# A change to a kernel

A Trainium2 kernel in Tile for eight cores. Each change is traced through the code before it is run; then its result is given, and at the end why.

## The reference

~~~python
import jax, jax.numpy as jnp
from jax import lax
import numpy as np
D_MODEL = 1024
BATCH = 1
SEQ = 512
DEPTH = 2
N_MIXERS = 2
N_HEADS = 16
HEAD_DIM = D_MODEL // N_HEADS
ATTN_WIDTH = N_HEADS * HEAD_DIM
Q_BLOCK = 128
POOL_WINDOWS = (2, 4, 8, 16)
N_POOL_GROUPS = len(POOL_WINDOWS)
POOL_GROUP_DIM = D_MODEL // N_POOL_GROUPS
D_FF = ((8 * D_MODEL // 3 + 255) // 256) * 256
N_ATTN_LAYERS = (DEPTH + 1) // 2
N_POOL_LAYERS = DEPTH // 2
EPS = 1e-6
kernel_name = "stickbreak_pool_interleaved_trunk"
def rmsnorm(x, g):
    xf = x.astype(jnp.float32)
    y = xf * lax.rsqrt(jnp.mean(xf * xf, axis=-1, keepdims=True) + EPS)
    return (y * g.astype(jnp.float32)).astype(x.dtype)
def stick_breaking_attention(h, w_qkv, q_gain, k_gain, w_o):
    B, S, _ = h.shape
    qkv = jnp.einsum('bsd,de->bse', h, w_qkv).reshape(B, S, 3, N_HEADS, HEAD_DIM)
    q = rmsnorm(qkv[:, :, 0], q_gain).transpose(0, 2, 1, 3)
    k = rmsnorm(qkv[:, :, 1], k_gain).transpose(0, 2, 1, 3)
    v = qkv[:, :, 2].transpose(0, 2, 1, 3)
    scale = HEAD_DIM ** -0.5
    n_blocks = S // Q_BLOCK
    q_blocks = q.reshape(B, N_HEADS, n_blocks, Q_BLOCK, HEAD_DIM).transpose(2, 0, 1, 3, 4)
    key_pos = jnp.arange(S)
    def one_block(args):
        q_blk, blk_idx = args
        q_pos = blk_idx * Q_BLOCK + jnp.arange(Q_BLOCK)
        z = jnp.einsum('bhqd,bhkd->bhqk', q_blk, k).astype(jnp.float32) * scale
        mask = key_pos[None, :] < q_pos[:, None]
        log_1m = jnp.where(mask, jax.nn.log_sigmoid(-z), 0.0)
        tail = lax.cumsum(log_1m, axis=3, reverse=True) - log_1m
        a = jnp.where(mask, jnp.exp(jax.nn.log_sigmoid(z) + tail), 0.0)
        return jnp.einsum('bhqk,bhkd->bhqd', a.astype(v.dtype), v)
    o = lax.map(one_block, (q_blocks, jnp.arange(n_blocks)))
    o = o.transpose(1, 3, 0, 2, 4).reshape(B, S, ATTN_WIDTH)
    return jnp.einsum('bse,ed->bsd', o, w_o)
def multiscale_pool_mixer(h, w_grp, scale):
    B, S, D = h.shape
    hf = h.astype(jnp.float32).reshape(B, S, N_POOL_GROUPS, POOL_GROUP_DIM)
    csum = jnp.cumsum(hf, axis=1)
    pos = jnp.arange(S)
    pooled = []
    for g, w in enumerate(POOL_WINDOWS):
        cg = csum[:, :, g]
        lagged = jnp.pad(cg, ((0, 0), (w, 0), (0, 0)))[:, :S]
        count = jnp.minimum(pos + 1, w).astype(jnp.float32)[None, :, None]
        pooled.append((cg - lagged) / count - hf[:, :, g])
    p = jnp.stack(pooled, axis=2).astype(h.dtype)
    y = jnp.einsum('bsgc,gce->bsge', p, w_grp).reshape(B, S, D)
    return y * scale
def swiglu_ffn(h, w_gu, w_down):
    gu = jnp.einsum('bsd,df->bsf', h, w_gu)
    gate, up = gu[..., :D_FF], gu[..., D_FF:]
    return jnp.einsum('bsf,fd->bsd', jax.nn.silu(gate) * up, w_down)
def setup_float32(seed: int = 0) -> dict:
    key = jax.random.key(0)
    ks = jax.random.split(key, 12)
    f32 = jnp.float32
    x = jax.random.normal(ks[0], (BATCH, SEQ, D_MODEL), f32)
    mix_norm = 1.0 + 0.02 * jax.random.normal(ks[1], (DEPTH, D_MODEL), f32)
    ffn_norm = 1.0 + 0.02 * jax.random.normal(ks[2], (DEPTH, D_MODEL), f32)
    attn_w_qkv = jax.random.normal(ks[3], (N_ATTN_LAYERS, D_MODEL, 3 * ATTN_WIDTH), f32) * D_MODEL ** -0.5
    attn_q_norm = 1.0 + 0.02 * jax.random.normal(ks[4], (N_ATTN_LAYERS, HEAD_DIM), f32)
    attn_k_norm = 1.0 + 0.02 * jax.random.normal(ks[5], (N_ATTN_LAYERS, HEAD_DIM), f32)
    attn_w_o = jax.random.normal(ks[6], (N_ATTN_LAYERS, ATTN_WIDTH, D_MODEL), f32) * ATTN_WIDTH ** -0.5
    pool_w = jax.random.normal(ks[7], (N_POOL_LAYERS, N_POOL_GROUPS, POOL_GROUP_DIM, POOL_GROUP_DIM), f32) * POOL_GROUP_DIM ** -0.5
    pool_scale = 1.0 + 0.02 * jax.random.normal(ks[8], (N_POOL_LAYERS, D_MODEL), f32)
    ffn_w_gu = jax.random.normal(ks[9], (DEPTH, D_MODEL, 2 * D_FF), f32) * D_MODEL ** -0.5
    ffn_w_down = jax.random.normal(ks[10], (DEPTH, D_FF, D_MODEL), f32) * D_FF ** -0.5
    return {"x": x, "mix_norm": mix_norm, "ffn_norm": ffn_norm,
            "attn_w_qkv": attn_w_qkv, "attn_q_norm": attn_q_norm, "attn_k_norm": attn_k_norm,
            "attn_w_o": attn_w_o, "pool_w": pool_w, "pool_scale": pool_scale,
            "ffn_w_gu": ffn_w_gu, "ffn_w_down": ffn_w_down}
def reference_float32(x, mix_norm, ffn_norm, attn_w_qkv, attn_q_norm, attn_k_norm, attn_w_o,
              pool_w, pool_scale, ffn_w_gu, ffn_w_down):
    for i in range(DEPTH):
        j = i // N_MIXERS
        h = rmsnorm(x, mix_norm[i])
        if i % N_MIXERS == 0:
            x = x + stick_breaking_attention(h, attn_w_qkv[j], attn_q_norm[j], attn_k_norm[j], attn_w_o[j])
        else:
            x = x + multiscale_pool_mixer(h, pool_w[j], pool_scale[j])
        h = rmsnorm(x, ffn_norm[i])
        x = x + swiglu_ffn(h, ffn_w_gu[i], ffn_w_down[i])
    return x
_drawn_inputs = setup_float32
def setup_float32(seed=0):
    import zlib
    import numpy as np
    out = dict(_drawn_inputs(seed))
    spreads = {}
    factors = {'mix_norm': 2.856,
     'ffn_norm': 3.239,
     'attn_q_norm': 8.0,
     'attn_k_norm': 8.0,
     'pool_scale': 5.133}
    for name, (base, spread) in spreads.items():
        noise = np.random.default_rng([zlib.crc32(name.encode()), seed]).standard_normal(out[name].shape)
        drawn = base * np.exp(spread * noise) if base else spread * noise
        out[name] = __import__('jax').numpy.asarray(drawn.astype(out[name].dtype))
    for name, factor in factors.items():
        out[name] = (out[name] * factor).astype(out[name].dtype)
    return out
def setup_inputs():
    return {k: jnp.asarray(v).astype(jnp.bfloat16) for k, v in setup_float32(0).items()}
def reference(**inputs):
    out = reference_float32(**{k: v.astype(jnp.float32) for k, v in inputs.items()})
    return jax.tree.map(lambda v: v.astype(jnp.bfloat16), out)
~~~

## The kernel

This version passes the check below. Parts that the changes do not touch are left out, as marked.

~~~python
import numpy as np
import ml_dtypes
from concourse import mybir, bass
BF = mybir.dt.bfloat16
F16 = mybir.dt.float16
F32 = mybir.dt.float32
ALU = mybir.AluOpType
AF = mybir.ActivationFunctionType
GROUPS = [list(range(8))]
P = 128
D = 1024
S = 512
NC_ = 8
H = 2
T = S // H
OWN = T // NC_
HALO = 16
NB = OWN // 16
PW = OWN + HALO
FF = 2816
FC = FF // NC_
FT = [(0, 128), (128, 128), (256, 96)]
EPS = 1e-6
I32 = mybir.dt.int32
RSQRT_MAGIC = 0x5F3759DF
RS_LEAD = -5.0 / 16.0
WINDOWS = (2, 4, 8, 16)
PIECES = [(0, 256), (256, 512), (512, 768), (768, 896), (896, 1024)]
def input_shard_spec():
    core = ("core_a", "core_b", "hbm")
    return {
        "attn_w_o": (None, core, None),
        "ffn_w_down": (None, core, None),
    }
def _bf_consts():
    ident = np.eye(128, dtype=np.float32)
    k = np.arange(128)
    upper = (k[:, None] > k[None, :]).astype(np.float32)
    block = ((k[:, None] // 64) == (k[None, :] // 64)).astype(np.float32) / 64.0
    masks = [(k[:, None] < (64 * h + np.arange(64))[None, :]).astype(np.float32) for h in range(2)]
    sel = (k[:, None] % 16 == np.arange(16)[None, :]).astype(np.float32)
    return np.concatenate([ident, upper, block, *masks, sel], axis=1)
def _late_consts():
    k = np.arange(128)
    mod32 = (k[:, None] % 32 == np.arange(32)[None, :]).astype(np.float32)
    sels = []
    for b in range(2):
        m = np.zeros((128, 128), np.float32)
        m[:, 16 * b:16 * b + 16] = k[:, None] % 16 == np.arange(16)[None, :]
        sels.append(m)
    return np.concatenate([mod32, *sels], axis=1)
def _core_tables():
    out = np.zeros((NC_, 4, OWN, H, 2, 4, PW), np.float32)
    for c in range(NC_):
        for h in range(H):
            k = h * T + c * OWN + np.arange(OWN)
            t = h * T + c * OWN + np.arange(PW)
            for i in range(8):
                w = WINDOWS[i // 2]
                d = t[None, :] - k[:, None]
                m = ((d >= 0) & (d < w)) / np.minimum(t + 1, w)[None, :] - (d == 0)
                out[c, i % 4, :, h, i // 4, i % 4] = RS_LEAD * m
    return out.reshape(NC_ * 4 * OWN, -1)
def kernel(tc, ins, outs):
    nc = tc.nc
    x = ins["x"]
    cst_np = _bf_consts()
    W = cst_np.shape[1]
    cst_d = nc.inline_tensor(cst_np.astype(ml_dtypes.bfloat16), name="cst_bf")
    tab_np = _core_tables()
    TW = tab_np.shape[1]
    tab_d = nc.inline_tensor(tab_np.astype(ml_dtypes.bfloat16), name="core_tab")
    cst2_np = _late_consts()
    cst2_d = nc.inline_tensor(cst2_np.astype(ml_dtypes.bfloat16), name="cst2_bf")
    ENG = mybir.EngineType
    with (
        tc.sbuf_pool(name="sb", bufs=1) as sb,
        tc.sbuf_pool(name="wk", bufs=2) as wk,
        tc.psum_pool(name="ps", bufs=1) as ps,
        tc.manual_schedule(engines={ENG.PE, ENG.Activation, ENG.DVE}),
    ):
        x_sb = wk.tile([P, 4, D], BF, name="x_sb", tag="big")
        def load_x(eng, b):
            eng.dma_start(out=x_sb[:, b, :], in_=x[0, b * 128:(b + 1) * 128, :])
        wraw = wk.tile([P, 8, 384], BF, name="wraw", tag="big")
        wqkv = sb.tile([P, 8, 384], F16, name="wqkv")
        wsrc = ins["attn_w_qkv"][0].rearrange("(c p) e -> p c e", p=P)
        def load_w(i):
            nc.sync.dma_start(out=wraw[:, :, i * 128:(i + 1) * 128], in_=wsrc[:, :, bass.ds(pid * 128 + i * 1024, 128)])
        cst = sb.tile([P, W], BF, name="cst")
        nc.scalar.dma_start(out=cst[:, 0:128], in_=cst_d[:, 0:128])
        load_x(nc.sync, 0)
        mixn = sb.tile([16, P], BF, name="mixn")
        nc.scalar.dma_start(out=mixn[:], in_=ins["mix_norm"][:, :].rearrange("l (c p) -> (l c) p", p=P))
        load_x(nc.scalar, 1)
        pid = nc.sync.partition_id()
        load_w(1)
        load_x(nc.sync, 2)
        load_x(nc.sync, 3)
        load_w(0)
        nc.sync.dma_start(out=cst[:, 128:W], in_=cst_d[:, 128:W])
        load_w(2)
        ident = cst[:, 0:128]
        upper = cst[:, 128:256]
        blk64 = cst[:, 256:384]
        msk = [cst[:, 384 + 64 * h:448 + 64 * h] for h in range(2)]
        sel = cst[:, 512:528]
        prm = sb.tile([44, P], BF, name="prm")
        for r, name in ((32, "attn_q_norm"), (33, "attn_k_norm")):
            nc.gpsimd.dma_start(out=prm[r:r + 1, :].rearrange("o (i d) -> o i d", i=2), in_=ins[name][:, :].unsqueeze(1).broadcast_to([1, 2, 64]))
        nc.gpsimd.dma_start(out=prm[16:32, :], in_=ins["ffn_norm"][:, :].rearrange("l (c p) -> (l c) p", p=P))
        nc.gpsimd.memset(prm[0:16, :], 0.0)
        nc.scalar.preload_act_table_set("natural_log_exp_and_others")
        xres = [sb.tile([P, D], BF, name=f"xres{h}") for h in range(H)]
        wo = sb.tile([P, D], BF, name="wo")
        nc.sync.dma_start(out=wo[:], in_=ins["attn_w_o"][0])
        wgu = [sb.tile([P, 8, 2 * FC], BF, name=f"wgu{l}") for l in range(2)]
        wdn = [sb.tile([P, 3, D], BF, name=f"wdn{l}") for l in range(2)]
        wp_raw = wk.tile([P, 8, 256], BF, name="wp_raw", tag="big")
        wp = sb.tile([P, 8, 256], F16, name="wp")
        psc = sb.tile([P, D], BF, name="psc")
        def ffn_pieces(l):
            src = ins["ffn_w_gu"][l].rearrange("(c p) f -> p c f", p=P)
            res = []
            for g in range(2):
                for q in range(2):
                    res.append((wgu[l][:, 4 * q:4 * q + 4, g * FC:(g + 1) * FC], src[:, 4 * q:4 * q + 4, bass.ds(pid * FC + g * FF, FC)]))
            res.append((wdn[l][:, 0:2, :], ins["ffn_w_down"][l, 0:256, :].rearrange("(k p) d -> p k d", p=P)))
            res.append((wdn[l][0:96, 2, :], ins["ffn_w_down"][l, 256:352, :]))
            return res
        ones = sb.tile([P, S], BF, name="ones")
        nc.vector.memset(ones[:], 1.0)
        oned = sb.tile([P, P], BF, name="oned")
        nc.vector.memset(oned[:], 1.0 / D)
        eps_hi = float(np.float32(EPS / P).astype(ml_dtypes.bfloat16))
        eps_lo = float(np.float32(EPS / P - eps_hi).astype(ml_dtypes.bfloat16))
        epst = [sb.tile([P, P], BF, name=f"epst{i}") for i in range(2)]
        for t, v in zip(epst, (eps_hi, eps_lo)):
            nc.vector.memset(t[:], v)
        xr_bank = [ps.tile([P, 512], F32, name=f"xr{h}") for h in range(H)]
        xr = [t[:, 0:8 * OWN].rearrange("p (c t) -> p c t", c=8) for t in xr_bank]
        def keep_clock(n, start=False):
            for i in range(2 * n):
                nc.tensor.matmul(xr_bank[1][:, 256:512], lhsT=ones[:, 0:128], rhs=ones[:, 0:256], start=start and i == 0, stop=True, skip_group_check=True)
        keep_clock(5, True)
        def rsqrt_act(out, in_, bias=0.0):
            nc.scalar.activation(out, in_, AF.Ln, bias=bias)
            return nc.scalar.activation(out, out, AF.Exp, scale=-0.5)
        ss = sb.tile([P, 4], F32, name="ss")
        xT = sb.tile([P, 8, S], BF, name="xT")
        def square(b):
            junk = wk.tile([P, D], BF, name="junk", bufs=1)
            nc.scalar.activation(junk[:], x_sb[:, b, :], AF.Square, accum_out=ss[:, b:b + 1])
        def turn(b):
            t_ps = ps.tile([P, 8, P], BF, name="t_ps", tag="mm", bufs=6)
            for c in range(8):
                nc.tensor.transpose(t_ps[:, c, :], x_sb[:, b, c * 128:(c + 1) * 128], ident)
            dst = xT[:, :, b * 128:(b + 1) * 128]
            nc.vector.tensor_copy(dst, t_ps[:])
        square(0)
        turn(0)
        prm_ps = ps.tile([P, 64], BF, name="prm_ps", tag="mm", bufs=6)
        nc.tensor.transpose(prm_ps[:, 0:16], mixn[:], ident[0:16, 0:16])
        prc = sb.tile([P, 34], F32, name="prc")
        nc.vector.tensor_copy(prc[:, 0:16], prm_ps[:, 0:16])
        pid_t = nc.tensor.partition_id()
        gmix = [prc[:, 8 * l:8 * l + 8] for l in range(2)]
        gsc = sb.tile([P, 32], F32, name="gsc")
        gmix1s = gsc[:, 8:16]
        gffns = [gsc[:, 16 + 8 * l:24 + 8 * l] for l in range(2)]
        qg = prc[:, 32:33]
        kg = sb.tile([P, 2], F32, name="kg")
        nc.vector.memset(kg[:], 0.0)
        def scale_act(i, chunks):
            for c in chunks:
                cs = slice(i * 128, (i + 1) * 128)
                nc.scalar.activation(wqkv[:, c, cs], wraw[:, c, cs], AF.Copy, scale=gmix[0][:, c:c + 1])
        def scale_w(eng, i, chunks=range(8)):
            for c in chunks:
                cs = slice(i * 128, (i + 1) * 128)
                eng.tensor_scalar(wqkv[:, c, cs], wraw[:, c, cs], gmix[0][:, c:c + 1], None, op0=ALU.mult)
        ms = sb.tile([P, 4], F32, name="ms")
        rx = sb.tile([P, 4], F32, name="rx")
        epsb = sb.tile([P, 4, P], BF, name="epsb")
        qT = [sb.tile([P, 4, 64], F16, name=f"qT{h}") for h in range(H)]
        kT = [sb.tile([P, S], F16, name=f"kT{hd}") for hd in range(2)]
        sqk = wk.tile([P, S], BF, name="sqk", bufs=1)
        sqq = [wk.tile([P, T], BF, name="sqq") for h in range(H)]
        rk = wk.tile([P, S], F32, name="rk", bufs=1)
        rq = [wk.tile([P, T], F32, name="rq") for h in range(H)]
        pk = ps.tile([P, S], F32, name="pk", tag="mm", bufs=6)
        pqa = ps.tile([P, T], F32, name="pqa", tag="mm", bufs=6)
        pq = [pqa[:], xr_bank[1][:, 0:T]]
        xTh = xT.rearrange("p c (b h q) -> p c b h q", b=4, h=2)
        def proj_k(lo, hi, cs=range(8)):
            for c in cs:
                nc.tensor.matmul(pk[:, lo:hi], lhsT=wqkv[:, c, 128:256], rhs=xT[:, c, lo:hi], start=c == 0 and lo == 0, stop=c == 7, skip_group_check=True)
        def proj_q(h, cs):
            for c in cs:
                nc.tensor.matmul(pq[h], lhsT=wqkv[:, c, 0:128], rhs=xTh[:, c, :, h, :], start=c == 0, stop=c == 7, skip_group_check=True)
        def mean_eps(pm, w, o):
            for b in range(4):
                nc.tensor.matmul(pm[:, b * w:(b + 1) * w], lhsT=epsb[:, b, :], rhs=ident[:, o:o + w], start=b == 0, stop=False, skip_group_check=True)
        def mean_sq(pm, sq):
            nc.tensor.matmul(pm[:], lhsT=blk64, rhs=sq[:], start=False, stop=True, skip_group_check=True)
        scale_w(nc.gpsimd, 1, range(6, 8))
        scale_w(nc.vector, 1, range(0, 2))
        square(1)
        turn(1)
        scale_w(nc.vector, 1, range(2, 6))
        for h in range(H):
            nc.gpsimd.memset(xres[h][:], 0.0)
        x3b = sb.tile([P, 8, P], BF, name="x3b")
        nc.gpsimd.memset(x3b[:], 0.0)
        for o, i_ in ffn_pieces(0):
            nc.sync.dma_start(out=o, in_=i_)
        for h in range(H):
            nc.sync.dma_start(out=xres[h][0:OWN, :], in_=x[0, bass.ds(pid * OWN + h * T, OWN), :])
        nc.sync.dma_start(out=wp_raw[:], in_=ins["pool_w"][0].rearrange("g (k p) e -> p (g k) e", p=P))
        nc.sync.dma_start(out=psc[:], in_=ins["pool_scale"][:, :].broadcast_to([P, D]))
        tab = sb.tile([P, TW], BF, name="tab")
        nc.sync.dma_start(out=tab[:], in_=tab_d[bass.ds(pid * P, P), :])
        cst2 = sb.tile([P, 288], BF, name="cst2")
        nc.sync.dma_start(out=cst2[:], in_=cst2_d[:, :])
        mod32 = cst2[:, 0:32]
        sel128 = [cst2[:, 32 + 128 * b:160 + 128 * b] for b in range(2)]
        later = ffn_pieces(1)
        def load_later(inst):
            o, i_ = later.pop(0)
            dma = nc.sync.dma_start(out=o, in_=i_)
            tc.add_manual_dep(dma.ins, inst.ins.name, mybir.DependencyInfo(mybir.DependencyClass.Sync, mybir.DependencyReason.DATA), reason="keep the queues free")
        keep_clock(1)
        turn(2)
        square(2)
        proj_k(0, 256, range(0, 4))
        turn(3)
        square(3)
        proj_k(0, 256, range(4, 8))
        proj_k(256, 384)
        nc.tensor.transpose(prm_ps[:, 16:50], prm[0:34, :], ident[0:34, 0:34])
        proj_k(384, 512)
        nc.vector.tensor_copy(prc[:, 16:34], prm_ps[:, 32:50])
        nc.vector.tensor_scalar(ms[:], ss[:], 1.0 / D, EPS, op0=ALU.mult, op1=ALU.add)
        for hd in range(2):
            r = slice(64 * hd, 64 * hd + 64)
            nc.vector.tensor_scalar(kg[r, hd:hd + 1], prc[r, 33:34], 0.125, None, op0=ALU.mult)
        nc.vector.tensor_scalar(epsb[:], ms[:].unsqueeze(2).broadcast_to([P, 4, P]), EPS, None, op0=ALU.mult)
        scale_w(nc.vector, 0, range(3, 8))
        scale_act(0, range(3))
        nc.scalar.activation(sqk[:], pk[:], AF.Square)
        rsqrt_act(rx[:], ms[:])
        scale_w(nc.gpsimd, 2)
        nc.gpsimd.tensor_scalar(gsc[:], prc[:, 0:32], RS_LEAD, None, op0=ALU.mult)
        pmk = ps.tile([P, S], F32, name="pmk", tag="mm", bufs=6)
        proj_q(0, range(0, 3))
        mean_eps(pmk, P, 0)
        mean_sq(pmk, sqk)
        proj_q(0, range(3, 8))
        nc.scalar.activation(rk[:], pmk[:], AF.Ln)
        nc.scalar.activation(sqq[0][:], pq[0], AF.Square)
        nc.scalar.activation(rk[:], rk[:], AF.Exp, scale=-0.5)
        pmq = ps.tile([P, T], F32, name="pmq", tag="mm", bufs=6)
        mean_eps(pmq, 64, 0)
        proj_q(1, range(0, 4))
        mean_sq(pmq, sqq[0])
        proj_q(1, range(4, 8))
        rsqrt_act(rq[0][:], pmq[:])
        nc.scalar.preload_act_table_set("softplus")
        def put_q(h):
            nc.vector.scalar_tensor_tensor(qT[h].rearrange("p b q -> p (b q)"), pq[h], qg, rq[h][:], op0=ALU.mult, op1=ALU.mult)
        def put_k(hd):
            nc.vector.scalar_tensor_tensor(kT[hd][:], pk[:], kg[:, hd:hd + 1], rk[:], op0=ALU.mult, op1=ALU.mult)
        put_k(0)
        put_q(0)
        put_k(1)
        raw = sb.tile([P, T], F32, name="qraw")
        nc.vector.tensor_copy(raw[:], pq[1])
        pq[1] = raw[:]
        def q_b():
            pmq = ps.tile([P, T], F32, name="pmq", tag="mm", bufs=6)
            mean_eps(pmq, 64, 64)
            mean_sq(pmq, sqq[1])
            return pmq
        def proj_v():
            pv = ps.tile([P, 4, 128], F32, name="pv", tag="mm", bufs=6)
            for b in range(4):
                for c in range(8):
                    nc.tensor.matmul(pv[:, b, :], lhsT=xT[:, c, b * 128:(b + 1) * 128], rhs=wqkv[:, c, 256:384],
                                     start=b == 0 and c == 0, stop=b == 3 and c == 7, skip_group_check=True)
            return pv
        v_sb = sb.tile([P, 4, 128], BF, name="v_sb")
        def evac_v(pv):
            for b in range(4):
                nc.vector.tensor_scalar(v_sb[:, b, :], pv[:, b, :], rx[:, b:b + 1], None, op0=ALU.mult)
        recv = [[sb.tile([P, NB, D], BF, name=f"recv{e}{h}") for h in range(H)] for e in range(3)]
        hall = [[sb.tile([P, NB, NC_, 16, 8], BF, name=f"hall{e}{h}") for h in range(H)] for e in range(2)]
        rall = [[sb.tile([P, NC_, 16, NB], F32, name=f"rall{e}{h}") for h in range(H)] for e in range(2)]
        pall = [sb.tile([P, 1 + NC_, 8, HALO], BF, name=f"pall{h}") for h in range(H)]
        nc.vector.memset(pall[0][:, 0], 0.0)
        oall = [sb.tile([P, 8, 256], BF, name="oall0"), sb.tile([P, 2, D], BF, name="oall1")]
        shared = [t[:] for e in recv for t in e] + [t[:] for e in hall + rall for t in e] + [t[:] for t in oall] + [t[:, 1:] for t in pall]
        with tc.collective(replica_groups=GROUPS, shared_outs=shared, sems=23 * H) as cc:
            sem = iter(cc.sems)
            def exchange(out, in_, **kw):
                s = next(sem)
                inc = cc.remote_dma_broadcast_einops(out, in_, remote_sem=s, **kw)
                cc.wait_inc(s, inc, acquire=[out])
# ... lines 308 to 312 left out
            def due(t):
                return sum(call(t) for call in duties)
            def scatter(e, h, b, src, lo=0, hi=D):
                exchange(recv[e][h][:, b, lo:hi], src[:, lo:hi], rearrange="R (S j) c -> S (R j) c", sizes=dict(S=8))
                arrival[e, h, b] = clock[0] + 2.2 + 0.55 * (hi - lo) / D
            def evac(i, out, in_, scale=1.0):
                if i % 2:
                    nc.scalar.activation(out, in_, AF.Copy, scale=scale)
                elif isinstance(scale, float):
                    nc.vector.tensor_copy(out, in_)
                else:
                    nc.vector.tensor_scalar(out, in_, scale, None, op0=ALU.mult)
            def block_cols(t, k, rows, b):
                return t[0:rows, k, 128 * b:128 * b + 128]
            OFF = [0, 256, 448, 576]
            NQ = [256, 192, 128, 64]
            def mask(t, h):
                for o, st in ((0, 256), (448, 128)):
                    v = t[:, o:o + 64 + st].rearrange("p (i q) -> p i q", q=64)[:, ::st // 64, :]
                    nc.vector.tensor_tensor(v, v, msk[h].unsqueeze(1).broadcast_to([P, 2, 64]), op=ALU.mult)
            class Att:
                pass
            def att_z(h):
                t = Att()
                t.a = wk.tile([P, 2, 640], BF, name="a_sb")
                t.sp = wk.tile([P, 2, 640], BF, name="sp")
                t.z = []
                for hd in range(2):
                    z0 = ps.tile([P, 448], F32, name="z0", tag="mm", bufs=6)
                    z1 = ps.tile([P, 192], F32, name="z1", tag="mm", bufs=6)
                    t.z.append((z0[:], z1[:]))
                    for i in range(4):
                        zt, o = (z0, OFF[i]) if i < 2 else (z1, OFF[i] - 448)
                        nc.tensor.matmul(zt[:, o:o + NQ[i]], lhsT=kT[hd][:, i * 128:(i + 1) * 128], rhs=qT[h][:, i:4, :],
                                         start=i % 2 == 0, stop=i % 2 == 1, skip_group_check=True)
                return t
            def att_sp(t, h, hd, masked=True):
                for zt, o, w in ((t.z[hd][0], 0, 448), (t.z[hd][1], 448, 192)):
                    nc.scalar.activation(t.sp[:, hd, o:o + w], zt, AF.Softplus)
                if masked:
                    mask(t.sp[:, hd], h)
            def att_spn(t, hd):
                for zt in t.z[hd]:
                    nc.scalar.activation(zt, zt, AF.Softplus, scale=-1.0)
            def exp_table():
                nc.scalar.preload_act_table_set("natural_log_exp_and_others")
            def att_tail(t, hd):
                for i in range(4):
                    zt, o = (t.z[hd][0], OFF[i]) if i < 2 else (t.z[hd][1], OFF[i] - 448)
                    nc.tensor.matmul(zt[:, o:o + NQ[i]], lhsT=upper, rhs=t.sp[:, hd, OFF[i]:OFF[i] + NQ[i]],
                                     start=False, stop=i == 3, skip_group_check=True)
                    for k in range(i + 1, 4):
                        nc.tensor.matmul(zt[:, o + NQ[i] - NQ[k]:o + NQ[i]], lhsT=ones[:, 0:128], rhs=t.sp[:, hd, OFF[k]:OFF[k] + NQ[k]],
                                         start=False, stop=k == 3, skip_group_check=True)
            def att_exp(t, h, hd):
                nc.scalar.activation(t.a[:, hd, 0:448], t.z[hd][0], AF.Exp, scale=-1.0)
                nc.scalar.activation(t.a[:, hd, 448:640], t.z[hd][1], AF.Exp, scale=-1.0)
                mask(t.a[:, hd], h)
            def att_av(t, h):
                po = ps.tile([P, 256], F32, name="po", tag="mm", bufs=6)
                for hd in range(2):
                    for i in range(4):
                        nc.tensor.matmul(po[64 * hd:64 * hd + 64, 256 - NQ[i]:256], lhsT=v_sb[:, i, 64 * hd:64 * hd + 64],
                                         rhs=t.a[:, hd, OFF[i]:OFF[i] + NQ[i]], start=i == 0, stop=i == 3, skip_group_check=True)
                ot = sb.tile([P, 1, T], BF, name=f"oT{h}")
                pov = po.rearrange("p (k s b j) -> p b s j k", k=4, s=8, b=2)
                for b in range(NB):
                    dst = block_cols(ot, 0, P, b).rearrange("p (s j k) -> p s j k", s=8, j=4)
                    nc.vector.tensor_copy(dst, pov[:, b])
                return ot
            def attn_out(h, ot, b, engs, split=False):
                part = wk.tile([P, D], BF, name="part", bufs=4)
                for c in range(2):
                    cs = slice(c * 512, (c + 1) * 512)
                    pd = ps.tile([P, 512], F32, name="pd", tag="mm", bufs=6)
                    nc.tensor.matmul(pd[:], lhsT=block_cols(ot, 0, P, b), rhs=wo[:, cs], start=True, stop=True)
                    evac(engs[c], part[:, cs], pd[:])
                    if split:
                        scatter(0, h, b, part, cs.start, cs.stop)
                if not split:
                    scatter(0, h, b, part)
            def start_residual(h):
                for c in range(8):
                    nc.tensor.matmul(xr[h][:, c, :], lhsT=xres[h][:, c * 128:(c + 1) * 128], rhs=ident[:, 0:OWN],
                                     start=c == 0, stop=False, skip_group_check=True)
            def fold(e, h, b):
                for c in range(8):
                    nc.tensor.matmul(xr[h][:, c, 16 * b:16 * b + 16], lhsT=recv[e][h][:, b, c * 128:(c + 1) * 128], rhs=sel,
                                     start=False, stop=False, skip_group_check=True)
            def mean_square(h, sq, w, slot):
                pm = xr_bank[h][:, 8 * OWN + slot:8 * OWN + slot + w]
                for t in epst:
                    nc.tensor.matmul(pm, lhsT=t[:], rhs=ones[:, 0:w], start=False, stop=False, skip_group_check=True)
                for c in range(8):
                    nc.tensor.matmul(pm, lhsT=oned[:], rhs=sq[:, c, :].rearrange("p (b j) -> p j b", b=NB), start=False, stop=c == 7, skip_group_check=True)
                return pm
            def rsqrt_dve(y, pm):
                rows, w = y.shape
                t, e_ = (wk.tile([rows, w], F32, name=f"{n}{w}") for n in ("t", "e"))
# ... lines 412 to 414 left out
                if w == 1:
                    steps.append(lambda: nc.vector.tensor_scalar(e_[:], y[:], y[:], pm, op0=ALU.mult, op1=ALU.mult))
                else:
                    steps.append(lambda: nc.vector.tensor_tensor(t[:], y[:], y[:], op=ALU.mult))
                    steps.append(lambda: nc.vector.tensor_tensor(e_[:], t[:], pm, op=ALU.mult))
# ... lines 420 to 429 left out
            def gather(e, h, b):
                xg = sb.tile([P, 16, 8], BF, name=f"xg{e}{h}{b}")
                nc.vector.tensor_tensor(xg.rearrange("p j c -> p c j"), xr[h][:, :, 16 * b:16 * b + 16], gffns[e].unsqueeze(2).broadcast_to([P, 8, 16]), op=ALU.mult)
                sent.add(("hall", e, h, b))
                exchange(hall[e][h][:, b].rearrange("p s j c -> p s (j c)"), xg.rearrange("p j c -> p (j c)"), repeat="R p t -> S p R t")
            def squares(h):
                sq = wk.tile([P, 8, OWN], BF, name="sq")
                nc.scalar.activation(sq[:], xr[h][:], AF.Square)
                return sq
            def gather_rms(e, h, sq):
                pm = mean_square(h, sq, OWN, e * OWN)
                r = sb.tile([P, OWN], F32, name=f"rms{e}{h}")
                rsqrt_dve(r, pm)
                clock[0] += 0.2
                yield clock[0] + 1.5
                sent.add(("rall", e, h))
                rtime[e, h] = clock[0] + (2.5 if (e, h) == (1, 1) else 1.9)
                exchange(rall[e][h].rearrange("p s j b -> p s (j b)"), r[:], repeat="R p t -> S p R t")
            def ffn(l, h, then):
                act = sb.tile([P, 3, T], BF, name=f"act{l}{h}")
# ... lines 450 to 453 left out
                rcs = {}
                inst = [None]
                order = (0, 1) if l == 0 else (1, 0)
                f0, fn = FT[2]
                w3 = wgu[l].rearrange("p c (g f) -> p c g f", g=2)[:, :, :, f0:f0 + fn]
                def load(unit):
                    for _ in range({(0, 1): (0, 1, 2, 2, 3), (1, 0): (3,)}.get((l, h), ()).count(unit)):
                        load_later(inst[0])
                def run_late(force=False):
                    while late and (force or late[0][0] <= clock[0]):
                        late.pop(0)[1]()
                def spare(t):
                    if late and late[0][0] <= t and ("rall", l, h) in sent:
                        late.pop(0)[1]()
                        return 1
                    return 0
                duties[:] = [spare]
                print("rtime",l,h,rtime.get((l,h)),clock[0])
                def after(dt, call, *args):
                    late.append((max(clock[0], rtime.get((l, h), 0.0)) + dt, lambda: call(*args)))
                    late.sort(key=lambda e: e[0])
                def gate_up(b):
                    pg = ps.tile([P, 2, 2, P], F32, name="pg", tag="mm", bufs=6)
                    for m in range(2):
                        for g in range(2):
                            for c in range(8):
                                inst[0] = nc.tensor.matmul(pg[:, g, m], lhsT=wgu[l][:, c, g * FC + m * P:g * FC + m * P + P], rhs=hv[:, b, c],
                                                           start=m == 0 and g == 0 and c == 0, stop=m == 1 and g == 1 and c == 7, skip_group_check=True)
                                if c % 4 == 3:
                                    yield 0.265
                                    run_late()
                            load(5 * order.index(b) + 2 * m + g)
                    late.append((max(clock[0], rtime.get((l, h), 0.0) + 0.9), lambda: scale(b, pg))) if b == order[1] else after(0.0, scale, b, pg)
                    late.sort(key=lambda e: e[0])
                def scale(b, pg):
                    need("rall", l, h)
                    rb = rv[:, :, b].unsqueeze(1).broadcast_to([P, 2, P])
                    gr = wk.tile([P, 2, P], F32, name="gr")
                    si = wk.tile([P, 2, P], BF, name="si")
                    nc.vector.tensor_tensor(gr[:], pg[:, 0], rb, op=ALU.mult)
                    nc.scalar.activation(si[:], gr[:], AF.Silu)
                    after(0.7, lambda: nc.vector.tensor_tensor(act[:, 0:2, b * P:b * P + P], pg[:, 1], si[:], op=ALU.mult))
                def narrow(b):
                    pt = ps.tile([P, 2, fn], F32, name="pt", tag="mm", bufs=6)
                    for c in range(8):
                        inst[0] = nc.tensor.matmul(pt[:], lhsT=hv[:, b, c], rhs=w3[:, c], start=c == 0, stop=c == 7, skip_group_check=True)
                        if c % 2:
                            yield 0.2
                            run_late()
                    load(5 * order.index(b) + 4)
                    after(0.0, narrow_silu, b, pt)
                def row_rms(b):
                    if b not in rcs:
                        rcs[b] = wk.tile([P, 1], F32, name="rc")
                        jk = wk.tile([P, P], BF, name="jk", bufs=1)
                        nc.vector.scalar_tensor_tensor(jk[:], rv[:, :, b], 1.0, ident, op0=ALU.mult, op1=ALU.mult, accum_out=rcs[b][:])
                    return rcs[b]
                def narrow_silu(b, pt):
                    need("rall", l, h)
                    rc = row_rms(b)
                    st = wk.tile([P, fn], BF, name="st")
                    nc.scalar.activation(st[:], pt[:, 0], AF.Silu, scale=rc[:])
                    row_rms(1 - b)
                    after(0.7, narrow_product, b, pt, st)
                def narrow_product(b, pt, st):
                    pr = wk.tile([P, fn], BF, name="pr")
                    nc.vector.tensor_tensor(pr[:], pt[:, 1], st[:], op=ALU.mult)
                    ready[b] = pr
                    if b == order[1]:
                        after(0.6, turn_product, b)
                def turn_product(b):
                    while b not in ready:
                        late.pop(0)[1]()
                    pr = ready[b]
                    if pr is None:
                        return
                    ready[b] = None
                    pa = ps.tile([P, P], BF, name="pa", tag="mm", bufs=6)
                    nc.tensor.transpose(pa[0:fn], pr[:], ident)
                    nc.vector.tensor_copy(block_cols(act, 2, fn, b), pa[0:fn])
# ... lines 534 to 538 left out
                def down(pd, b, lo, hi, ms_):
                    for m in ms_:
                        fn = FT[m][1]
                        nc.tensor.matmul(pd[:, 0:hi - lo], lhsT=block_cols(act, m, fn, b), rhs=wdn[l][0:fn, m, lo:hi], start=m == 0, stop=m == 2)
                    run_late()
                    return 0.263 * len(ms_) * (hi - lo) / 512
                def new_pd():
                    return ps.tile([P, 512], F32, name="pd", tag="mm", bufs=6)
                halves_c = ((0, 512), (512, 1024))
                if l == 0 or h == 0:
                    for b in order:
                        part = wk.tile([P, D], BF, name="part", bufs=4)
# ... lines 551 to 559 left out
                        for (lo, hi), pd in zip(halves_c, pds):
                            yield down(pd, b, lo, hi, (0, 1, 2) if last else (2,))
                            evac(1, part[:, lo:hi], pd[:], rcs[b][:])
                            if last:
# ... lines 564 to 568 left out
                else:
# ... lines 570 to 575 left out
                    for i, b, ms_ in seq:
# ... lines 577 to 585 left out
                        part = wk.tile([P, hi - lo], BF, name=f"parth{hi - lo}", bufs=6)
                        evac(n if n > 4 else 1, part[:], pds[i, b][:, 0:hi - lo], rcs[b][:])
                        n += 1
                        exchange(recv[2][h][:, b, lo:hi], part[:], rearrange="R (S j) c -> S (R j) c", sizes=dict(S=8))
                        arrival[2, h, b, i] = clock[0] + 2.2
            def after_attention(h):
                for b in range(NB):
                    yield arrival[0, h, b]
                    fold(0, h, b)
                    clock[0] += 0.2
                yield clock[0] + 0.25
                for b in range(NB):
                    gather(0, h, b)
                sq = squares(h)
                yield clock[0] + 1.1
                yield from gather_rms(0, h, sq)
            def pool_layer(h):
                sq = wk.tile([P, 8, OWN], BF, name="sqp")
                xg = wk.tile([P, 8, OWN], BF, name="xgp")
                for b in range(NB):
                    yield arrival[1, h, b]
                    fold(1, h, b)
                    clock[0] += 0.2
                nc.vector.tensor_tensor(xg[:], xr[h][:], gmix[1].unsqueeze(2).broadcast_to([P, 8, OWN]), op=ALU.mult)
                nc.scalar.activation(sq[:], xr[h][:], AF.Square)
                yield clock[0] + 1.0
                pm = xr_bank[1 - h][:, 10 * OWN:11 * OWN]
                for t in epst:
                    nc.tensor.matmul(pm, lhsT=t[:], rhs=ones[:, 0:OWN], start=False, stop=False, skip_group_check=True)
                for c in range(8):
                    nc.tensor.matmul(pm, lhsT=oned[:], rhs=sq[:, c, :], start=False, stop=c == 7, skip_group_check=True)
                xt = wk.tile([P, 2, P], BF, name="xt")
                xt_ps = ps.tile([P, 2, P], BF, name="xt_ps", tag="mm", bufs=6)
# ... lines 619 to 621 left out
                jr = wk.tile([P, OWN], BF, name="jr")
                mt = wk.tile([P, 1], F32, name="mt")
                nc.vector.scalar_tensor_tensor(jr[:], pm, 1.0, mod32, op0=ALU.mult, op1=ALU.mult, accum_out=mt[:])
                rt = wk.tile([P, 1], F32, name="rt")
                n = rsqrt_dve(rt, mt[:])
                print("pool fills",n,clock[0])
                mix = wk.tile([P, 2, 4 * PW], BF, name="mix")
                nc.vector.tensor_scalar(mix.rearrange("p k t -> p (k t)"), tab[:, h * 8 * PW:(h + 1) * 8 * PW], rt[:], None, op0=ALU.mult)
                clock[0] += 0.4
                yield clock[0] + 2.1 + 0.25 * n
                pp_ps = ps.tile([P, 8, PW], F32, name="pp_ps", tag="mm", bufs=6)
                for k in range(2):
                    nc.tensor.matmul(pp_ps[:, 4 * k:4 * k + 4, :].rearrange("p c t -> p (c t)"), lhsT=xt[:, k, :], rhs=mix[:, k, :], start=k == 0, stop=k == 1, skip_group_check=True)
                pn = sb.tile([P, 8, HALO], BF, name=f"pn{h}")
                nc.scalar.copy(pn[:], pp_ps[:, :, OWN:])
                exchange(pall[h][:, 1:], pn[:], repeat="R p c t -> S p R c t")
                pp = wk.tile([P, 8, OWN], BF, name="pp")
                nc.scalar.copy(pp[:], pp_ps[:, :, 0:OWN])
                clock[0] += 0.3
                come = clock[0] + 2.8
                yield clock[0] + 0.85
                def project(out, src):
                    for g in range(4):
                        for ec in range(2):
                            for k in range(2):
                                nc.tensor.matmul(out[:, 2 * g + ec], lhsT=wp[:, 2 * g + k, ec * 128:(ec + 1) * 128], rhs=src(2 * g + k),
                                                 start=False, stop=False, skip_group_check=True)
# ... lines 649 to 653 left out
                if h + 1 < H:
                    nc.gpsimd.tensor_copy(pall[h + 1][:, 0], pall[h][:, NC_])
                project(xr[h][:, :, 0:HALO], lambda c: pall[h][:, bass.ds(pid_t, 1), c, :])
                clock[0] += 0.35
                yield clock[0] + 0.2
# ... lines 659 to 662 left out
                if h == H - 1:
                    nc.vector.tensor_copy(x3b[:, :, 0:OWN], xr[h][:])
            def finish_rows():
                for b in (1, 0):
# ... lines 667 to 671 left out
                xo = wk.tile([P, 2, 4, OWN], BF, name="xo")
                nc.scalar.copy(xo[:], xr[0].rearrange("p (g k) t -> p k g t", k=2))
                yield clock[0] + 0.5
                ot = sb.tile([P, 2, P], BF, name="ofin0")
                pf = ps.tile([P, 2, P], BF, name="pf", tag="mm", bufs=6)
# ... lines 677 to 680 left out
                exchange(oall[0][:], ot.rearrange("p k d -> p (k d)"), repeat="R p f -> S p R f")
                dst = outs[0][0, 0:T, :].rearrange("(r t) (g f) -> g t r f", r=8, g=4)
                for g in range(4):
                    nc.sync.dma_start(out=dst[g], in_=oall[0][32 * g:32 * g + 32])
            def finish(h):
                yield clock[0] + 1.0
                ot = sb.tile([OWN, D], BF, name=f"ofin{h}")
                dst = outs[0][0, h * T:(h + 1) * T, :].rearrange("(p b) c -> p b c", b=2)
                for i, (lo, hi) in enumerate(PIECES):
                    src = xr_bank[i - 3][:, 0:hi - lo] if i > 2 else ps.tile([P, hi - lo], F32, name="po3", tag="mm", bufs=6)[:]
                    for c in range(lo // 128, hi // 128):
                        nc.tensor.matmul(src[:, c * 128 - lo:c * 128 - lo + 128], lhsT=x3b[:, c, :], rhs=ident, start=c == lo // 128, stop=False, skip_group_check=True)
                    for b in (1, 0):
                        while (2, h, b, i) not in arrival:
                            yield clock[0] + 0.2
                        yield arrival[2, h, b, i]
                        nc.tensor.matmul(src, lhsT=sel128[b], rhs=recv[2][h][:, b, lo:hi], start=False, stop=b == 0, skip_group_check=True)
                        clock[0] += 0.26 * (hi - lo) / 512
                    evac(i, ot[:, lo:hi], src[0:OWN])
                    exchange(oall[h][:, :, lo:hi], ot[:, lo:hi], repeat="R (j b) c -> S (R j) b c", sizes=dict(b=2))
                    eng = nc.scalar if i == len(PIECES) - 1 else nc.sync
                    eng.dma_start(out=dst[:, :, lo:hi], in_=oall[h][:, :, lo:hi])
                yield clock[0]
            def out_b(t1):
# ... lines 705 to 720 left out
                for k in range(2):
                    nc.vector.tensor_tensor(wp.rearrange("p (g k) e -> p g k e", k=2)[:, :, k, :], wp_raw.rearrange("p (g k) e -> p g k e", k=2)[:, :, k, :],
                                            psc.rearrange("p (g e) -> p g e", g=4), op=ALU.mult)
            chains = []
            def step(ch):
                if not isinstance(ch, list):
                    ch = next(c for c in chains if c[1] is ch)
                clock[0] = max(clock[0], ch[0])
                try:
                    ch[0] = next(ch[1])
                except StopIteration:
                    chains.remove(ch)
            def poll():
                while any(ch[0] <= clock[0] for ch in chains):
                    step(min((ch for ch in chains if ch[0] <= clock[0]), key=lambda ch: ch[0]))
            def launch(gen):
                chains.append([clock[0], gen])
            def need(*what):
                while what not in sent:
                    step(min(chains, key=lambda c: c[0]))
            def run(l, h, then):
                for dur in ffn(l, h, then):
                    clock[0] += dur
                    poll()
# ... lines 745 to 757 left out
            for hd in range(2):
                att_exp(t0, 0, hd)
            rsqrt_act(rq[1][:], pmq[:])
            keep_clock(3)
            ot0 = att_av(t0, 0)
            keep_clock(1)
            clock[0] = 100.0
            for b in range(NB):
# ... lines 766 to 769 left out
            t1 = att_z(1)
            keep_clock(1)
            chA = after_attention(0)
            launch(chA)
# ... lines 774 to 785 left out
            exp_table()
            keep_clock(1)
            chB = out_b(t1)
            launch(chB)
# ... lines 790 to 797 left out
~~~

## The check

Each version is built for the chip and then run in the instruction-level simulator with its race detector on. The run must end, and the outputs must be finite and agree with the reference within bounds. A version can fail by a data race, a semaphore race, a deadlock, NaN or inf, wrong values, a read of memory that it has not written, or a refusal by the build. The simulator fills memory that was never written with NaN and refuses most reads of bytes that still belong to an earlier tile. Tile gives a tile its slot at its first write; tiles of one tag take their slots in the order in which the code first writes them, while other ready work may be reordered; a deadlock over slots is found when the kernel is built.

## Change 1, to the kernel above

~~~diff
--- before.py
+++ after.py
@@ -90,8 +90,6 @@
         cst = sb.tile([P, W], BF, name="cst")
         nc.scalar.dma_start(out=cst[:, 0:128], in_=cst_d[:, 0:128])
         load_x(nc.sync, 0)
-        mixn = sb.tile([16, P], BF, name="mixn")
-        nc.scalar.dma_start(out=mixn[:], in_=ins["mix_norm"][:, :].rearrange("l (c p) -> (l c) p", p=P))
         load_x(nc.scalar, 1)
         pid = nc.sync.partition_id()
         load_w(1)
@@ -106,6 +104,8 @@
         msk = [cst[:, 384 + 64 * h:448 + 64 * h] for h in range(2)]
         sel = cst[:, 512:528]
         prm = sb.tile([44, P], BF, name="prm")
+        mixn = sb.tile([16, P], BF, name="mixn")
+        nc.scalar.dma_start(out=mixn[:], in_=ins["mix_norm"][:, :].rearrange("l (c p) -> (l c) p", p=P))
         for r, name in ((32, "attn_q_norm"), (33, "attn_k_norm")):
             nc.gpsimd.dma_start(out=prm[r:r + 1, :].rearrange("o (i d) -> o i d", i=2), in_=ins[name][:, :].unsqueeze(1).broadcast_to([1, 2, 64]))
         nc.gpsimd.dma_start(out=prm[16:32, :], in_=ins["ffn_norm"][:, :].rearrange("l (c p) -> (l c) p", p=P))
@@ -114,6 +114,8 @@
         xres = [sb.tile([P, D], BF, name=f"xres{h}") for h in range(H)]
         wo = sb.tile([P, D], BF, name="wo")
         nc.sync.dma_start(out=wo[:], in_=ins["attn_w_o"][0])
+        for h in range(H):
+            nc.sync.dma_start(out=xres[h][0:OWN, :], in_=x[0, bass.ds(pid * OWN + h * T, OWN), :])
         wgu = [sb.tile([P, 8, 2 * FC], BF, name=f"wgu{l}") for l in range(2)]
         wdn = [sb.tile([P, 3, D], BF, name=f"wdn{l}") for l in range(2)]
         wp_raw = wk.tile([P, 8, 256], BF, name="wp_raw", tag="big")
@@ -128,6 +130,21 @@
             res.append((wdn[l][:, 0:2, :], ins["ffn_w_down"][l, 0:256, :].rearrange("(k p) d -> p k d", p=P)))
             res.append((wdn[l][0:96, 2, :], ins["ffn_w_down"][l, 256:352, :]))
             return res
+        for o, i_ in ffn_pieces(0):
+            nc.sync.dma_start(out=o, in_=i_)
+        nc.sync.dma_start(out=wp_raw[:], in_=ins["pool_w"][0].rearrange("g (k p) e -> p (g k) e", p=P))
+        nc.sync.dma_start(out=psc[:], in_=ins["pool_scale"][:, :].broadcast_to([P, D]))
+        tab = sb.tile([P, TW], BF, name="tab")
+        nc.sync.dma_start(out=tab[:], in_=tab_d[bass.ds(pid * P, P), :])
+        cst2 = sb.tile([P, 288], BF, name="cst2")
+        nc.sync.dma_start(out=cst2[:], in_=cst2_d[:, :])
+        mod32 = cst2[:, 0:32]
+        sel128 = [cst2[:, 32 + 128 * b:160 + 128 * b] for b in range(2)]
+        later = ffn_pieces(1)
+        def load_later(inst):
+            o, i_ = later.pop(0)
+            dma = nc.sync.dma_start(out=o, in_=i_)
+            tc.add_manual_dep(dma.ins, inst.ins.name, mybir.DependencyInfo(mybir.DependencyClass.Sync, mybir.DependencyReason.DATA), reason="keep the queues free")
         ones = sb.tile([P, S], BF, name="ones")
         nc.vector.memset(ones[:], 1.0)
         oned = sb.tile([P, P], BF, name="oned")
@@ -137,6 +154,9 @@
         epst = [sb.tile([P, P], BF, name=f"epst{i}") for i in range(2)]
         for t, v in zip(epst, (eps_hi, eps_lo)):
             nc.vector.memset(t[:], v)
+        x3b = sb.tile([P, 8, P], BF, name="x3b")
+        for t in [*xres, x3b]:
+            nc.vector.memset(t[:], 0.0)
         xr_bank = [ps.tile([P, 512], F32, name=f"xr{h}") for h in range(H)]
         xr = [t[:, 0:8 * OWN].rearrange("p (c t) -> p c t", c=8) for t in xr_bank]
         def keep_clock(n, start=False):
@@ -156,13 +176,16 @@
             for c in range(8):
                 nc.tensor.transpose(t_ps[:, c, :], x_sb[:, b, c * 128:(c + 1) * 128], ident)
             dst = xT[:, :, b * 128:(b + 1) * 128]
-            nc.vector.tensor_copy(dst, t_ps[:])
+            for cs in ((slice(0, 4), slice(4, 8)) if b == 3 else (slice(0, 8),)):
+                nc.vector.tensor_copy(dst[:, cs], t_ps[:, cs])
         square(0)
         turn(0)
         prm_ps = ps.tile([P, 64], BF, name="prm_ps", tag="mm", bufs=6)
         nc.tensor.transpose(prm_ps[:, 0:16], mixn[:], ident[0:16, 0:16])
         prc = sb.tile([P, 34], F32, name="prc")
         nc.vector.tensor_copy(prc[:, 0:16], prm_ps[:, 0:16])
+        square(1)
+        turn(1)
         pid_t = nc.tensor.partition_id()
         gmix = [prc[:, 8 * l:8 * l + 8] for l in range(2)]
         gsc = sb.tile([P, 32], F32, name="gsc")
@@ -204,32 +227,8 @@
         def mean_sq(pm, sq):
             nc.tensor.matmul(pm[:], lhsT=blk64, rhs=sq[:], start=False, stop=True, skip_group_check=True)
         scale_w(nc.gpsimd, 1, range(6, 8))
-        scale_w(nc.vector, 1, range(0, 2))
-        square(1)
-        turn(1)
-        scale_w(nc.vector, 1, range(2, 6))
-        for h in range(H):
-            nc.gpsimd.memset(xres[h][:], 0.0)
-        x3b = sb.tile([P, 8, P], BF, name="x3b")
-        nc.gpsimd.memset(x3b[:], 0.0)
-        for o, i_ in ffn_pieces(0):
-            nc.sync.dma_start(out=o, in_=i_)
-        for h in range(H):
-            nc.sync.dma_start(out=xres[h][0:OWN, :], in_=x[0, bass.ds(pid * OWN + h * T, OWN), :])
-        nc.sync.dma_start(out=wp_raw[:], in_=ins["pool_w"][0].rearrange("g (k p) e -> p (g k) e", p=P))
-        nc.sync.dma_start(out=psc[:], in_=ins["pool_scale"][:, :].broadcast_to([P, D]))
-        tab = sb.tile([P, TW], BF, name="tab")
-        nc.sync.dma_start(out=tab[:], in_=tab_d[bass.ds(pid * P, P), :])
-        cst2 = sb.tile([P, 288], BF, name="cst2")
-        nc.sync.dma_start(out=cst2[:], in_=cst2_d[:, :])
-        mod32 = cst2[:, 0:32]
-        sel128 = [cst2[:, 32 + 128 * b:160 + 128 * b] for b in range(2)]
-        later = ffn_pieces(1)
-        def load_later(inst):
-            o, i_ = later.pop(0)
-            dma = nc.sync.dma_start(out=o, in_=i_)
-            tc.add_manual_dep(dma.ins, inst.ins.name, mybir.DependencyInfo(mybir.DependencyClass.Sync, mybir.DependencyReason.DATA), reason="keep the queues free")
-        keep_clock(1)
+        scale_w(nc.vector, 1, range(0, 6))
+        keep_clock(2)
         turn(2)
         square(2)
         proj_k(0, 256, range(0, 4))
@@ -245,10 +244,10 @@
             r = slice(64 * hd, 64 * hd + 64)
             nc.vector.tensor_scalar(kg[r, hd:hd + 1], prc[r, 33:34], 0.125, None, op0=ALU.mult)
         nc.vector.tensor_scalar(epsb[:], ms[:].unsqueeze(2).broadcast_to([P, 4, P]), EPS, None, op0=ALU.mult)
-        scale_w(nc.vector, 0, range(3, 8))
-        scale_act(0, range(3))
+        scale_w(nc.gpsimd, 0, range(5, 7))
+        scale_w(nc.vector, 0, range(0, 5))
         nc.scalar.activation(sqk[:], pk[:], AF.Square)
-        rsqrt_act(rx[:], ms[:])
+        scale_act(0, range(7, 8))
         scale_w(nc.gpsimd, 2)
         nc.gpsimd.tensor_scalar(gsc[:], prc[:, 0:32], RS_LEAD, None, op0=ALU.mult)
         pmk = ps.tile([P, S], F32, name="pmk", tag="mm", bufs=6)
@@ -259,6 +258,7 @@
         nc.scalar.activation(rk[:], pmk[:], AF.Ln)
         nc.scalar.activation(sqq[0][:], pq[0], AF.Square)
         nc.scalar.activation(rk[:], rk[:], AF.Exp, scale=-0.5)
+        rsqrt_act(rx[:], ms[:])
         pmq = ps.tile([P, T], F32, name="pmq", tag="mm", bufs=6)
         mean_eps(pmq, 64, 0)
         proj_q(1, range(0, 4))
~~~

### Trace

1. The diff, hunk by hunk.
 - The `mixn` tile and its `nc.scalar` DMA move from before `load_x(nc.scalar, 1)` to after `prm` is declared.
 - The two `xres[h][0:OWN, :]` DMAs on `nc.sync` move up to just after the `wo` load.
 - `ffn_pieces(0)`, `wp_raw` (tag "big", bufs 2), `psc`, `tab`, `cst2`, `mod32`, `sel128`, `later` and `load_later` move up to just after `ffn_pieces` is defined.
 - `x3b` moves up. The zero fills of `xres[0]`, `xres[1]` and `x3b` move from `nc.gpsimd` to `nc.vector`, after the `epst` fills.
 - `turn(3)` evacuates its PSUM tile in two copies of four chunks each.
 - `square(1)` and `turn(1)` move up behind the first `prc` copy.
 - `wqkv` block 1 is now scaled by VectorE for chunks 0 to 5 in one run. The old mid-block goes, and `keep_clock(1)` becomes `keep_clock(2)`.
 - `wqkv` block 0 is split over gpsimd (5, 6), vector (0 to 4) and scalar (7).
 - `rsqrt_act(rx[:], ms[:])` moves behind the second `Exp` on `rk`.

2. `mixn`. The only printed reader is `nc.tensor.transpose(prm_ps[:, 0:16], mixn[:], ident[0:16, 0:16])`, after `turn(0)`. The DMA is still traced before it, so Tile gives the transpose its wait. `prm` is another tile and shares no bytes with it. The `mixn` move is harmless.

3. Names used by the moved sync DMAs. Is `pid` bound where `bass.ds(pid * OWN + h * T, OWN)` now stands? `pid = nc.sync.partition_id()` comes before `load_w(1)`, ahead of the new place. `TW`, `tab_d`, `cst2_d`, `wgu`, `wdn`, `psc` and `wp_raw` are all bound above the moved lines. `load_later` is first called inside `ffn`. Names close.

4. `xres`, the writers in program order. In the old text, `nc.gpsimd.memset(xres[h][:], 0.0)` came first for both h, and later in the same hunk `nc.sync.dma_start(out=xres[h][0:OWN, :], in_=x[0, ...])` filled rows 0 to 31. Zeros first, data on top.
 In the new text, the DMA line stands directly after the `wo` load. Later comes `for t in [*xres, x3b]: nc.vector.memset(t[:], 0.0)`. The trips are:
 - t = `xres[0]`, shape [128, 1024], all 128 partitions and all 1024 columns;
 - t = `xres[1]`, the same extent;
 - t = `x3b`, [128, 8, 128].
 The first two trips cover rows 0 to 31, the rows the DMAs have just been asked to fill.

5. Is it a race, with the winner open? Both accesses belong to Tile tiles, and Tile tracks write-after-write dependencies from the access history, in the order traced. The memset of `xres[0]` overlaps the DMA of `xres[0]`, so it waits for that DMA's completion semaphore. No unordered pair exists, so the memset always lands last and rows 0 to 31 end as 0.0 in both halves. Nothing is unwritten either: the memset writes every byte.

6. Could a later write put the data back? The old block that held the DMA is removed in the hunk with `scale_w(nc.gpsimd, 1, range(6, 8))`, so there is only one DMA per half. No other printed line writes `xres`, before or after. The left-out lines 745 to 790 and the omitted stretches are unchanged by the diff and are not relied on.

7. Who reads it? `start_residual(h)` computes `nc.tensor.matmul(xr[h][:, c, :], lhsT=xres[h][:, c * 128:(c + 1) * 128], rhs=ident[:, 0:OWN], start=c == 0, ...)`. Output column t sums `xres[h][k, ...] * ident[k, t]` over k, which picks row t, with t from 0 to 31. Rows 32 to 127 meet zeros of the identity. So the rows that matter are exactly the 32 rows that were cleared. `xr[h]` therefore starts at 0 where it should start at this core's own rows of x.

8. Size of the error. `fold(0, h, b)` adds the attention result onto `xr`. In the reference, `x = x + stick_breaking_attention(...)` with x of unit variance; here the first x is missing. `gather` and `squares` read `xr`, so the input and the RMS of the first FFN are also taken from the attention output alone. Everything after it (pool layer, second FFN, output) inherits this. At position 0 the strict mask `key_pos < q_pos` admits no key, so the attention output is zero. The row then stays at zero through layer 0, where the reference has x plus its FFN. That is an error of order one, well outside rounding.

9. Does a zero row give inf or NaN first? `mean_square` adds the two `epst` tiles over 128 partitions, about 1e-6, so the argument of the inverse root is positive. `rsqrt_dve` is partly left out; its argument is positive and finite, and its products with a zero row should be finite. No non-finite value follows from the printed lines.

10. A hang from DVE waiting on the DMA? VectorE is under manual order, so the `xres` memset now stalls the engine until the two `xres` DMAs complete. Those come on `nc.sync` after x loads, weight loads and `wo`, none of which needs VectorE. `wp_raw` needs a "big" slot that `x_sb` or `wraw` must release, and its readers include VectorE work, but it is traced behind the `xres` DMAs. The loads that the `x_sb` and `wraw` readers need are traced ahead of it. No cycle shows.

11. `turn(3)` in halves: `dst[:, cs]` and `t_ps[:, cs]` are both [128, 4, 128], and slices 0:4 and 4:8 cover all eight chunks. The source is a bf16 PSUM read by VectorE, which the Trainium skill's PSUM page allows at element alignment. Tag "mm" sees the same order as before: `t_ps`, `prm_ps`, `t_ps`.

12. `wqkv` coverage. Block 1: vector 0 to 5 and gpsimd 6, 7 make eight. Block 0: vector 0 to 4, gpsimd 5, 6, scalar 7 make eight. All operands are in SBUF, so gpsimd is legal. `gmix[0]` reads `prc[:, 0:8]`, copied before. Each chunk is written before `proj_k` or `proj_q` reads it.

13. `rx` moved: its first printed reader, `evac_v`, is only defined later, and the Ln and Exp stand before `preload_act_table_set("softplus")`, so the loaded set still holds both functions. This one costs nothing in values.

14. Weighing. Everything except step 4 closes. The zero fill overwrites the residual rows on every schedule, in a defined order, without race, NaN or hang. The forecast is a run that ends with finite but wrong outputs.

Verdict before the run: it gives wrong values (chance of passing: 3 in 100).

### Result

The version gave wrong values.

~~~text
AssertionError: relative error 5.008752e-01 > 2e-2
assert 0.5008751987570413 < 0.02
~~~

## Trying a fix

Step 4 found this fault: the full `xres` fills follow the row loads. The relative error 5.008752e-01 against the bound 2e-2 is the lost residual. The zeros must precede the loads; moving only that fill up keeps the loads early and the fill on VectorE.

~~~diff
--- before.py
+++ after.py
@@ -113,4 +113,6 @@
         nc.scalar.preload_act_table_set("natural_log_exp_and_others")
         xres = [sb.tile([P, D], BF, name=f"xres{h}") for h in range(H)]
+        for t in xres:
+            nc.vector.memset(t[:], 0.0)
         wo = sb.tile([P, D], BF, name="wo")
         nc.sync.dma_start(out=wo[:], in_=ins["attn_w_o"][0])
@@ -156,6 +158,5 @@
             nc.vector.memset(t[:], v)
         x3b = sb.tile([P, 8, P], BF, name="x3b")
-        for t in [*xres, x3b]:
-            nc.vector.memset(t[:], 0.0)
+        nc.vector.memset(x3b[:], 0.0)
         xr_bank = [ps.tile([P, 512], F32, name=f"xr{h}") for h in range(H)]
         xr = [t[:, 0:8 * OWN].rearrange("p (c t) -> p c t", c=8) for t in xr_bank]
~~~

Each `xres` tile is now filled first, and its row load waits for that fill, so rows 0 to 31 keep x and rows 32 to 127 stay zero. The two fills wait for no load, so they add no cycle on VectorE, and no tile or byte is added. The split block scales cover all eight chunks. A second value fault hidden by the large error is the remaining risk, and it looks small. Chance of passing: 93 in 100.

The patched version passed the check.

The run confirms that zeros before the loads restore the values, and no second fault showed; the patched version was not run on a chip. The patch cures the fault and keeps every part of the change except the place of the two `xres` fills. The two row loads now wait for VectorE, and the `ones` fill stands behind both fills. No other printed place needs mending. The other hunks were run only together.

## Why change 1 failed

The deciding rule comes from Tile's dependency tracking: two writes of the same bytes are ordered as the code traces them, so a fill traced after a load waits for it and lands last. Before the change, `nc.gpsimd.memset(xres[h][:], 0.0)` stood ahead of the load. A chip would be harmed too: the synchronised order itself is wrong, so the same zeros would be read (not run).

The trace in hindsight. The forecast was right. Step 4 decided it, by writing down the old order and the new order of the `xres` memset and DMA. Step 5 settled which write lands last, and step 7 showed that the 32 cleared rows are the ones read. Step 1 has a slip in its last item, since `rk` has one `Exp`, behind its `Ln`, and not two. Step 6 has another: it calls lines 745 to 790 left out, though some lines in that range are printed; none of those writes `xres`. Step 7 reads the body of `start_residual`, but its call stands in left-out lines; the two runs bear out that the rows are read.

The failing run settles the doubts of step 5 (race) and step 10 (a hang from VectorE waiting on the DMA): it ended and reported only a value error. It also bears out step 9, which leaned on the partly left-out `rsqrt_dve` to expect finite values. The patched version keeps the edits of steps 11 to 13, so together they do not break the check.

To carry over. When a change moves a load earlier, or moves a whole-tile memset of the same tile, list every writer of those bytes in traced order: Tile keeps that order faithfully, so a zero fill traced after the load erases it without a race.
